# A change to a kernel

A Trainium2 kernel in raw Bass. Each change is traced through the code before it is run; then its result is given, and at the end why.

## The inputs

From the reference program:

~~~python
D_MODEL = 1024
BATCH = 1
SEQ = 128
DEPTH = 2
DEC_BATCH = 1
DEC_SEQ = 512
PAST_LEN = 128
GRID_W = 64
MLA_HEADS = 8
Q_LORA = 384
KV_LORA = 256
QK_NOPE = 64
QK_ROPE = 32
V_HEAD = 64
MLA_W = MLA_HEADS * V_HEAD
SOFTMAX_SCALE = (QK_NOPE + QK_ROPE) ** -0.5
ROPE_BASE = 10000.0
Q_BLOCK = 128
CONV_W = 256
CONV_K = 31
GMLP_W = 256
GMLP_GROUPS = 4
GMLP_CHUNK = 128
POOL_W = 256
POOL_WINDOWS = (2, 4, 8, 16)
POOL_GROUPS = 4
N_BRANCH = 4
D_FF = 2816
FFN_K = 3
NORM_EPS = 1e-6
OFF_KV = Q_LORA
OFF_CONV = OFF_KV + KV_LORA + QK_ROPE
OFF_GMLP = OFF_CONV + 2 * CONV_W
OFF_POOL = OFF_GMLP + 2 * GMLP_W
OFF_GATE = OFF_POOL + POOL_W
D_IN = OFF_GATE + N_BRANCH * D_MODEL
kernel_name = "hybrid_diffusion_parallel_mla_conv_gmlp_pool_step"
~~~

The reference program's inputs, by name, type and shape:

~~~text
x_prompt: float32 [1, 128, 1024]
x_sample: float32 [1, 512, 1024]
cache_ckv: float32 [1, 2, 128, 256]
cache_kpe: float32 [1, 2, 128, 32]
c: float32 [1, 1024]
c_ctx: float32 [1024]
ada_w: float32 [2, 1024, 6144]
ada_b: float32 [2, 6144]
pre_mix_g: float32 [2, 1024]
post_mix_g: float32 [2, 1024]
pre_ffn_g: float32 [2, 1024]
post_ffn_g: float32 [2, 1024]
w_in: float32 [2, 1024, 6048]
b_gate: float32 [2, 4096]
q_norm_g: float32 [2, 384]
w_q_b: float32 [2, 384, 768]
kv_norm_g: float32 [2, 256]
w_kv_b: float32 [2, 256, 1024]
w_o_mla: float32 [2, 512, 1024]
conv_dw: float32 [2, 31, 256]
conv_dw_b: float32 [2, 256]
conv_ln_g: float32 [2, 256]
conv_ln_b: float32 [2, 256]
w_conv_out: float32 [2, 256, 1024]
gmlp_ln_g: float32 [2, 256]
gmlp_ln_b: float32 [2, 256]
gmlp_ws: float32 [2, 4, 128, 128]
gmlp_bs: float32 [2, 4, 128]
w_gmlp_out: float32 [2, 256, 1024]
pool_w: float32 [2, 4, 64, 64]
pool_scale: float32 [2, 256]
w_pool_out: float32 [2, 256, 1024]
w_out: float32 [2, 1024, 1024]
ffn_up: float32 [2, 1024, 5632]
ffn_dw: float32 [2, 3, 5632]
ffn_dw_b: float32 [2, 5632]
ffn_down: float32 [2, 2816, 1024]
~~~

## The kernel

This version passes the check below. Parts that the changes do not touch are left out, as marked.

~~~python
from contextlib import ExitStack
import numpy as np
import concourse.bass as bass
from concourse import mybir
from concourse.alu_op_type import AluOpType as ALU
F32 = mybir.dt.float32
F32R = mybir.dt.float32r
I32 = mybir.dt.int32
ACT = mybir.ActivationFunctionType
AX = mybir.AxisListType
P = 128
DEPTH = 2
# ... lines 13 to 26 left out
FFC = D_FF // P
# ... lines 28 to 43 left out
SLOTS = 4
# ... lines 45 to 124 left out
def trunk_kernel(nc, x_in, cond_in, w_ada, w_lin, w_merge, w_pair, params_in, tables_in, ctx_ckv, ctx_kpe, const_in,
                 y_out, ckv_out, kpe_out):
    with ExitStack() as ctx:
# ... lines 128 to 190 left out
        E0 = A_END + 2 * DC * TOK
        sq = u("sq", E0, 2 * TOK, shape=[2, TOK])
        sq_sum = u("sq_sum", E0 + 2 * TOK, TOK)
        inv_rms = sq_sum
        ada_pre = u("ada_pre", DC * TOK, ADA_MIX * D_MODEL, shape=[ADA_MIX, D_MODEL])
        ada_pre_part = u("ada_pre_part", E0 + 4632, ADA_MIX * P, shape=[ADA_LOADS, 2, ADA_MIX // 2 // ADA_LOADS, P])
        diag_next = u("diag_next", E0 + 3872, NBLK * P, shape=[NBLK, P])
        inv_next = u("inv_next", E0 + 4512, TOK)
        out_sq2 = u("out_sq2", DC * TOK, 2 * TOK, shape=[2, TOK])
        out_xy = u("out_xy", 10 * TOK, TOK)
        out_xy_sum = u("out_xy_sum", 11 * TOK, TOK)
        out_sq2_sum = u("out_sq2_sum", 12 * TOK, TOK)
        inv_up = u("inv_up", 13 * TOK, TOK)
        down_sq2 = u("down_sq2", E0 + 1936, 2 * TOK, shape=[2, TOK])
        down_xy = u("down_xy", E0 + 4512, TOK)
        down_xy_sum = u("down_xy_sum", E0 + 5160, TOK)
        down_sq2_sum = u("down_sq2_sum", E0 + 5808, TOK)
        conv_tmp = u("conv_tmp", E0, 656)
        sum_a = u("sum_a", E0 + 656, PPAD)
        pool_x = u("pool_x", E0 + 5792, PPAD)
        sum_b = u("sum_b", E0 + 6456, PPAD)
        q_raw_lo = u("q_raw_lo", A_END + 4 * TOK, 2 * TOK, F32R, shape=[2, TOK])
        ident_r = u("ident_r", E0 + 4384, P, F32R)
        neg_max = u("neg_max", E0 + 4256, QK + 5, F32R)
        q_rot_hi = u("q_rot_hi", E0 + 3224, 2 * DEC_SEQ, F32R, shape=[2, DEC_SEQ])
        q_rot_lo = [u("q_rot_lo0", E0 + 1320, DEC_SEQ, F32R), u("q_rot_lo1", A_END + 9128, DEC_SEQ, F32R)]
        hx = u("hx", E0 + 1936, 2 * TOK, shape=[2, TOK])
        diag = u("diag", E0 + 3224, NBLK * P, shape=[NBLK, P])
        gate_t = u("gate_t", E0, 2 * TOK, shape=[2, TOK])
        macc = u("macc", E0 + 2 * TOK, TOK)
        mtmp = u("mtmp", E0 + 3 * TOK, TOK)
        ws_t = u("ws_t", E0 + 3872, 4 * P)
        pw = u("pw", E0 + 4512, 10 * P)
        act = u("act", DC * TOK, FFC * TOK, shape=[FFC, TOK])
        F0 = (DC + FFC) * TOK
        up_x = u("up_x", 0, 4 * 648, shape=[4, 648])
        up_y = u("up_y", E0, 4 * CONV_TOK, shape=[4, CONV_TOK])
        up_t = u("up_t", 4 * 648, 2 * CONV_TOK, shape=[2, CONV_TOK])
        hx_up = u("hx_up", F0, 2 * TOK, shape=[2, TOK])
        diag_up = u("diag_up", F0 + 2 * TOK, NBLK * P, shape=[NBLK, P])
        diag_up2 = u("diag_up2", F0 + 2 * TOK + NBLK * P, NBLK * P, shape=[NBLK, P])
        ada_raw = u("ada_raw", E0 + 2584, ADA_TRIO * D_MODEL, shape=[ADA_TRIO, D_MODEL])
        ada_part = u("ada_part", E0 + 2584 + ADA_TRIO * D_MODEL, ADA_TRIO * 2 * P, shape=[2, ADA_TRIO, P])
        a_hi = u("a_hi", F0, 2 * TOK, F32R, shape=[2, TOK])
        a_lo = u("a_lo", F0 + 2 * TOK, 2 * TOK, F32R, shape=[2, TOK])
# ... lines 236 to 242 stand in the diff
        ps = ctx.enter_context(nc.psum_tensor("ps", [P, 8, 512], F32))
        def pset(s):
            return ps[:, 2 * s:2 * s + 2, :]
        def halves(s, lo=0, hi=P):
            return ps[lo:hi, 2 * s:2 * s + 2, 0:HALF]
        def line(s, n, lo=0, hi=P):
            return pset(s).rearrange("p a b -> p (a b)")[lo:hi, 0:n]
        def region(s, g, lo=0, hi=P):
            return ps[lo:hi, 2 * s + g, 0:(SEQ, DEC_SEQ)[g]]
        def two(ap):
            return ap.rearrange("p (a b) -> p a b", a=2)
        def sem(name):
            return ctx.enter_context(nc.semaphore(name))
        const_in_place = sem("const_in_place")
        x_loaded = sem("x_loaded")
        raw_loaded = [sem(f"raw_loaded{s}") for s in range(SLOTS)]
        raw_empty = [sem(f"raw_empty{s}") for s in range(SLOTS)]
        w_split = [sem(f"w_split{s}") for s in range(SLOTS)]
        w_used = [sem(f"w_used{s}") for s in range(SLOTS)]
        set_full = [sem(f"set_full{s}") for s in range(4)]
        set_empty = [sem(f"set_empty{s}") for s in range(4)]
        layer_free = sem("layer_free")
        par_loaded = sem("par_loaded")
        ws_loaded = sem("ws_loaded")
        ada_loaded = sem("ada_loaded")
        ada_pre_loaded = [sem(f"ada_pre_loaded{i}") for i in range(ADA_LOADS)]
        ada_pre_summed = sem("ada_pre_summed")
        inv_ready = sem("inv_ready")
        ada_summed = sem("ada_summed")
        mod_ready = sem("mod_ready")
        conv1_done = sem("conv1_done")
        ctx_loaded = sem("ctx_loaded")
        pw_loaded = sem("pw_loaded")
        pw_used = sem("pw_used")
        cond_tanh = sem("cond_tanh")
        cond_ready = sem("cond_ready")
        sum_ready = sem("sum_ready")
        diag_ready = sem("diag_ready")
        x_new = sem("x_new")
        x_summed = sem("x_summed")
        par_free = sem("par_free")
        tables_loaded = sem("tables_loaded")
        gain_ready = sem("gain_ready")
        yb_ready = sem("yb_ready")
        sq2_ready = sem("sq2_ready")
# ... lines 288 to 324 left out
        a_part = sem("a_part")
        a_ready = sem("a_ready")
# ... lines 327 to 346 left out
        def _(sp):
            sp.dma_start(const[:, :], const_in).then_inc(const_in_place, 16)
            sp.dma_start(cond[:, :, :], cond_in).then_inc(const_in_place, 16)
            def load_linear(L, phase, first_round, rounds):
                with sp.Fori(0, rounds) as r:
                    for s in range(SLOTS):
                        sp.wait_ge(raw_empty[s], ring_round(L, phase, first_round + 1) + r)
                        src = w_lin[bass.ds(L * LIN_BLOCKS + r * SLOTS + (LIN0[phase] + first_round * SLOTS + s), 1)]
                        sp.dma_start(w_raw[:, s, :], src.rearrange("a p n -> (a p) n")).then_inc(raw_loaded[s], 16)
            with sp.Fori(0, DEPTH) as L:
# ... lines 357 to 371 left out
                with sp.Fori(0, DC) as d:
                    at = 0
                    for b, n in enumerate(MERGE_SIZES):
                        s, k = b % SLOTS, b // SLOTS
                        sp.wait_ge(raw_empty[s], ring_round(L, "merge", k + 1) + d * MERGE_ROUNDS)
                        src = w_merge[bass.ds(L * DC + d, 1), :, at * P:(at + n) * P]
                        sp.dma_start(w_raw[:, s, 0:n * P], src.rearrange("a p n -> (a p) n")).then_inc(raw_loaded[s], 16)
# ... lines 379 to 387 left out
        def _(pool):
# ... lines 389 to 391 left out
            def split(L, phase, r, nth, s, n, step=None):
# ... lines 393 to 399 left out
                for t in range(0, n, step):
                    part = slice(t * P, (t + step) * P)
                    last = pool.tensor_tensor(w_lo[:, s, part], w_raw[:, s, part], w_hi[:, s, part], ALU.subtract)
# ... lines 403 to 405 left out
            def split_linear(L, phase, rounds, first=0):
                with pool.Fori(0, rounds - first) as r:
# ... lines 408 to 411 left out
            with pool.Fori(0, DEPTH) as L:
# ... lines 413 to 434 left out
                with pool.Fori(0, DC) as d:
# ... lines 436 to 441 left out
        def _(pe):
# ... lines 443 to 464 left out
            def first_group(L, phase, rhs, k_wait, together=DC):
# ... lines 466 to 482 left out
                for s in range(4):
                    for k in range(together, DC):
# ... lines 485 to 490 left out
                        elif s == 3:
# ... lines 492 to 500 left out
            def sum_over_partitions(L, phase, s, k, n, src=sq_sum):
                begin(L, phase, s, k)
                pe.wait_ge(sum_ready, n)
                for b in range(NBLK):
                    last = pe.matmul(ps[:, 2 * s, b:b + 1], src[:, BLOCK_COL[b]:BLOCK_COL[b] + P], ones[:, 0:1],
                                     start=True, stop=True)
                last.then_inc(set_full[s], 1)
            def spread(L, phase, s, k, n, src=diag):
                begin(L, phase, s, k)
                pe.wait_ge(diag_ready, n)
                pe.matmul(ps[:, 2 * s, 0:P], ones, src[:, 0, :], start=True, stop=True)
                pe.matmul(ps[:, 2 * s + 1, :], ones, src[:, 1:NBLK, :].rearrange("p a b -> p (a b)"),
                          start=True, stop=True).then_inc(set_full[s], 1)
            def output_sums(L, phase, n_sum, n_diag, xy, sq2, src):
# ... lines 515 to 522 left out
                spread(L, phase, 2, 0, n_diag + 1, src)
# ... lines 524 to 547 left out
            with pe.Fori(0, DEPTH) as L:
# ... lines 549 to 711 left out
                for h in range(HEADS):
# ... lines 713 to 729 left out
                    elif h % 2 == 0:
# ... lines 731 to 752 left out
                with pe.Fori(0, DC) as d:
# ... lines 754 to 783 left out
                first_group(L, "up", h_part, lambda k: pe.wait_ge(h_ready, L * 2 * DC + (DC + k + 1)))
                def up_step(i, trio=None, ada_set=0):
                    for j in range(4):
                        pe.wait_ge(set_empty[j], set_use(L, "up", j, 1) + i)
                        if trio is not None and j == ada_set:
                            ada(trio, j)
                        product(L, "up", i * 2, j, two_blocks(j), h_part, used=(2 * j - 1) % SLOTS)
                with pe.Fori(0, 3) as r:
                    up_step(r * 3 + 1, late_trio(L, 2) + r * 2, 1)
                    up_step(r * 3 + 2, late_trio(L, 3) + r * 2, 3)
                    up_step(r * 3 + 3)
                up_step(10, late_trio(L, 8), 1)
                def down_chunk(pass_, chunk, nth, slot, n, start, stop):
                    pe.wait_ge(w_split[slot], ring_round(L, "down", 1) + nth)
                    pe.wait_ge(a_ready, L * (2 * FFC) + chunk + 1)
                    for s in range(4):
                        if start:
                            begin(L, "down", s, pass_)
                        hi, lo = a_part_of(n, True), a_part_of(n, False)
                        whi, wlo = w_hi[:, slot, s * P:(s + 1) * P], w_lo[:, slot, s * P:(s + 1) * P]
                        for i, (w, a) in enumerate(((whi, hi), (whi, lo), (wlo, hi))):
                            for j in range(2):
                                last = pe.matmul(ps[:, 2 * s + j, 0:HALF], w, a[:, j * HALF:(j + 1) * HALF],
                                                 start=(start and i == 0), stop=(stop and i == 2))
                        if stop:
                            last.then_inc(set_full[s], 1)
                    if not stop:
                        last.then_inc(w_used[slot], 1)
                def last_chunks(q, first):
                    end = (q + 1) * FFC - 1
                    for s in range(4):
                        for n in range(first, end + 1):
                            slot = n % SLOTS
                            pe.wait_ge(w_split[slot], ring_round(L, "down", 1) + n // SLOTS)
                            pe.wait_ge(a_ready, L * (2 * FFC) + n + 1)
                            hi, lo = a_part_of(n, True), a_part_of(n, False)
                            whi, wlo = w_hi[:, slot, s * P:(s + 1) * P], w_lo[:, slot, s * P:(s + 1) * P]
                            for i, (w, a) in enumerate(((whi, hi), (whi, lo), (wlo, hi))):
                                for j in range(2):
                                    last = pe.matmul(ps[:, 2 * s + j, 0:HALF], w, a[:, j * HALF:(j + 1) * HALF],
                                                     start=False, stop=(n == end and i == 2))
                            if n == end:
                                last.then_inc(set_full[s], 1)
                            elif s == 3:
                                last.then_inc(w_used[slot], 1)
                for q in range(2):
# ... lines 830 to 838 stand in the diff
                        last_chunks(0, LAST4 + 2)
                last_chunks(1, FFC + LAST4)
                output_sums(L, "tail", L * NSUM + 4, L * NDIAG + 5, down_xy_sum, down_sq2_sum, diag)
        @block.scalar
        def _(ac):
            def full(L, phase, s, k):
                ac.wait_ge(set_full[s], set_use(L, phase, s, k + 1))
            def square(dst, src, L, n, first, i=0):
                ac.wait_ge(sq_used, L * SQ_LAYER + (n + (1 if first else 0)) + i)
                ac.activation(dst, src, ACT.Square).then_inc(sq_ready, 1)
            def release_after_square(s, L, n, i=0):
                ac.wait_ge(sq_ready, L * SQ_LAYER + (n + 1) + i)
                ac.sem_inc(set_empty[s], 1)
            def chunk(t, k):
                return t[:, bass.ds(k, 1), :].rearrange("p a b -> p (a b)")
            def keep_inv_rms(L, phase, s, k, n, dst):
                full(L, phase, s, k)
                for c0, m, g in REGIONS:
                    last = ac.activation(dst[:, c0:c0 + m], region(s, g), ACT.Copy)
                last.then_inc(inv_ready, 1)
                ac.wait_ge(inv_ready, n)
                ac.sem_inc(set_empty[s], 1)
            def next_h(L, phase, k, n, n_inv, hx, inv):
                keep_inv_rms(L, phase, 1, k, n_inv, inv)
                for c in range(DC):
                    ac.wait_ge(t_ready, n * DC + (c + 1))
                    for c0, m, g in REGIONS:
                        last = ac.activation(h_hi[:, c, c0:c0 + m], hx[:, c % 2, c0:c0 + m], ACT.Identity, bias=mod_b[:, c, g:g + 1])
                    last.then_inc(hi_ready, 1)
            def output_tile(s, c, L, n, first=False):
                ac.activation(yb[:, c, 0:SAMPLE0], ps[:, 2 * s, 0:SAMPLE0], ACT.Copy, scale=mod_g[:, c, 0:1])
                ac.activation(yb[:, c, SAMPLE0:HALF], ps[:, 2 * s, SAMPLE0:HALF], ACT.Copy, scale=mod_g[:, c, 1:2])
                ac.activation(yb[:, c, HALF:TOK], ps[:, 2 * s + 1, 0:HALF], ACT.Copy, scale=mod_g[:, c, 1:2]).then_inc(yb_ready, 1)
                square(two(sq[:, s % 2, :]), halves(s), L, n, first)
                release_after_square(s, L, n)
            def square_of_scaled(c, buf, n):
                ac.wait_ge(sq2_used, n)
                ac.wait_ge(yb_ready, n + 1)
                ac.activation(buf[:, c % 2, :], yb[:, c, :], ACT.Square).then_inc(sq2_ready, 1)
            for s in range(4):
                ac.sem_inc(set_empty[s], 1)
            ac.sem_inc(layer_free, 1)
            ac.wait_ge(const_in_place, 32)
            ac.activation(cond_t[:, :, :], cond[:, :, :], ACT.Tanh, scale=0.5).then_inc(cond_tanh, 1)
            def load_ada(L, n, i=0):
                row = L * (2 * ADA) + (ADA_MIX + n * ADA_TRIO) + i * ADA_TRIO
                ac.dma_start(ada_raw[:, :, :], w_ada[bass.ds(row, ADA_TRIO)].rearrange("a p n -> p a n")).then_inc(ada_loaded, 16)
            def keep_ada(s, dst, t=0, n=ADA_TRIO):
                at = HALF + 2 * t
                return ac.activation(dst.rearrange("p a b -> p (a b)"), ps[:, 2 * s, at:at + 2 * n], ACT.Copy)
# ... lines 889 to 898 left out
            ac.activation(mod[:, 0:ADA_MIX, :].rearrange("p a b -> p (a b)"), ps[:, 0, 0:2 * ADA_MIX], ACT.Copy).then_inc(mod_ready, 1)
            ac.wait_ge(mod_ready, 1)
            ac.sem_inc(set_empty[0], 1)
            with ac.Fori(0, DEPTH) as L:
# ... lines 903 to 911 left out
                for t in range(QC + KVC):
                    s = tile_done(t)
                    dst = qa[:, t, :] if t < QC else kv_raw[:, t - QC, :]
                    ac.activation(two(dst), halves(s), ACT.Copy).then_inc(p1_copied, 1)
# ... lines 916 to 921 left out
                ac.activation(two(kpe_raw[64:P, 0:TOK]), halves(s, 64, P), ACT.Copy).then_inc(set_empty[s], 1)
# ... lines 923 to 933 left out
                for c in range(2):
# ... lines 935 to 937 left out
                    ac.activation(two(br[:, 4 + c, :]), halves(s), ACT.Copy).then_inc(set_empty[s], 1)
# ... lines 939 to 942 left out
                    ac.activation(pool_x[:, EDGE:EDGE + SEQ], ps[:, 2 * s, 0:SEQ], ACT.Copy)
                    ac.activation(pool_x[:, p0:p0 + in_first], ps[:, 2 * s, SAMPLE0:HALF], ACT.Copy)
                    ac.activation(pool_x[:, p0 + in_first:p0 + DEC_SEQ], ps[:, 2 * s + 1, 0:DEC_SEQ - in_first], ACT.Copy)\
# ... lines 946 to 955 left out
                def expanded_q(h):
# ... lines 957 to 960 left out
                    ac.activation(q_raw_hi[0:QK, hd, SAMPLE0:SAMPLE0 + DEC_SEQ], region(s, 1, 0, QK), ACT.Copy)
                    ac.activation(q_raw_hi[0:QK, hd, 0:SEQ], region(s, 0, 0, QK), ACT.Copy)
                    ac.activation(q_rot_hi[0:QK_NOPE, hd, :], region(s, 1, 0, QK_NOPE), ACT.Copy).then_inc(q_part, 1)
                def rotated_q(h):
                    hd = h % 2
                    ac.wait_ge(q_sum, L * HEADS + h + 1)
                    ac.activation(q_rot_hi[QK_NOPE:QK, hd, :], hx[64:96, 0, 0:DEC_SEQ], ACT.Copy)
                    ac.activation(q_rot_lo[hd][0:QK_NOPE, :], q_raw_lo[0:QK_NOPE, hd, SAMPLE0:SAMPLE0 + DEC_SEQ], ACT.Copy).then_inc(q_hi_ready, 1)
                def expanded_k(p):
                    s = attn_full(("k", p))
                    for hd in range(2):
                        ac.activation(k_hi[0:QK_NOPE, hd, :], line(s, NKEY, 64 * hd, 64 * hd + 64), ACT.Copy).then_inc(k_ready, 1)
                def expanded_v(p):
                    s = attn_full(("v", p))
                    ac.activation(v_sum[p % 2][:, :, 0:3:2, :], line(s, NKEY).rearrange("p (b a d) -> p b a d", b=6, a=2), ACT.Copy)\
                        .then_inc(set_empty[s], 1)
                def shift_kept(h):
                    hd = h % 2
                    s = attn_full(("t", h))
                    ac.activation(q_rot_hi[QK:QK + 1, hd, :], ps[QK:QK + 1, 2 * s, :], ACT.Copy)
                    ac.activation(q_raw_hi[QK:QK + 1, hd, SAMPLE0:SAMPLE0 + DEC_SEQ], ps[QK:QK + 1, 2 * s, :], ACT.Copy)
                    ac.activation(q_raw_hi[QK:QK + 1, hd, 0:SEQ], ps[QK:QK + 1, 2 * s + 1, 0:SEQ], ACT.Copy).then_inc(set_empty[s], 1)
# ... lines 983 to 986 left out
                def sums_kept(h):
                    s = attn_full(("o", h))
                    lo = 64 - 64 * (h % 2)
                    ac.activation(sums_t[0:64, :], line(s, HALF, lo, lo + 64), ACT.Copy)
                    ac.activation(sums_t[64:P, :], line(s, TOK, lo, lo + 64)[:, HALF:TOK], ACT.Copy).then_inc(sums_ready, 1)
                def pool_scaled(c):
                    s = attn_full(("pool", c))
                    ac.activation(two(br[:, 8 + c, :]), halves(s), ACT.Copy, scale=par[:, PCOL["pool_scale"] + c:PCOL["pool_scale"] + c + 1])\
# ... lines 995 to 1000 left out
                for h in range(HEADS):
# ... lines 1002 to 1010 left out
                    if h == HEADS - 2:
                        s = attn_full(("c", 0))
                        ac.activation(conv_tok[:, 0:NBLK - 1, :].rearrange("p b n -> p (b n)"), line(s, 1024), ACT.Copy).then_inc(set_empty[s], 1)
                        s = attn_full(("c", 1))
                        ac.activation(conv_tok[:, NBLK - 1, :], line(s, 256), ACT.Copy).then_inc(set_empty[s], 1)
# ... lines 1016 to 1033 left out
                        last.then_inc(conv_pre, 1)
                convolution_branch()
                ac.wait_ge(attn_ready, (L + 1) * HEADS + 1)
                ac.wait_ge(qkv_out, (L + 1) * 32)
                for n, c in enumerate(SPLIT_ORDER):
                    if n == BRANCH_SPLIT[2]:
                        ac.wait_ge(conv_silu, (L + 1) * 2)
                        load_ada(L, 0)
                    ac.activation(br_hi[:, c, :], br[:, c, :], ACT.Copy).then_inc(br_part, 1)
                ac.wait_ge(br_ready, (L + 1) * 10)
                def merge_step(d):
                    for b, (s, k) in enumerate((s, k) for s, k, branch in MERGE_PLAN if branch is None):
                        ac.wait_ge(set_full[s], set_use(L, "merge", s, k + 1) + d * 2)
                        ac.sem_inc(w_used[GATE_LAST_SLOT[b]], 1)
                        if b == 3:
                            load_ada(L, 1, d)
                            keep_ada(s, mod[:, bass.ds(d * ADA_TRIO + ADA, ADA_TRIO), :]).then_inc(mod_ready, 1)
                        if b == 0:
                            ac.wait_ge(merge_sum, (L * DC + d) + 1)
                        elif b >= 2:
                            ac.wait_ge(set_empty[b], set_use(L, "merge", b, 1) + d * 2 + 1)
                        ac.activation(two(gate_t[:, b % 2, :]), halves(s), ACT.Tanh, scale=0.5, bias=half_gate[:, bass.ds(d + BRANCHES[b] * DC, 1)])\
                            .then_inc(gate_ready, 1)
                        ac.wait_ge(gate_ready, (L * DC + d) * 4 + (b + 1))
                        ac.sem_inc(set_empty[s], 1)
                    ac.wait_ge(merge_sum, (L * DC + d) + 2)
                    dst = mg_hi[:, d, :] if isinstance(d, int) else chunk(mg_hi, d)
                    ac.activation(dst, macc[:, :], ACT.Copy, scale=0.5).then_inc(mg_part, 1)
                with ac.Fori(0, DC) as d:
                    merge_step(d)
                ac.wait_ge(mg_ready, (L + 1) * DC)
                ac.wait_ge(gain_ready, 2 * L + 1)
                for i in range(2):
                    for j in range(4):
                        full(L, "out", j, i)
                        if j == 3:
                            ac.sem_inc(w_used[SLOTS - 1], 1)
                        if i == 1 and j == 0:
                            load_ada(L, ADA_TRIOS + 1)
                            keep_ada(j, mod[:, FFC:ADA, :], 0, 2)
                            keep_ada(j, mod[:, 2:3, :], 2, 1).then_inc(mod_ready, 1)
                        c = 4 * i + j
                        output_tile(j, c, L, SQ_OUT + c)
                        square_of_scaled(c, out_sq2, L * 2 * DC + c)
                keep_inv_rms(L, "gap2", 2, 0, L * NINV + 3, inv_rms)
                next_h(L, "gap2", 1, L * 2 + 1, L * NINV + 4, hx_up, inv_up)
# ... lines 1080 to 1088 stand in the diff
                        if j == ada_set and keep is not None:
                            if keep == "rows":
                                load_ada(L, ADA_TRIOS + trio[0] + 1, trio[1])
                                keep_ada(j, mod[:, bass.ds(row, ADA_TRIO), :]).then_inc(mod_ready, 1)
                            else:
                                keep_ada(j, mod[:, FFC - 1:FFC, :], 0, 1)
                                keep_ada(j, mod[:, 0:2, :], 1, 2).then_inc(mod_ready, 1)
                        if j % 2 == 0:
                            ac.wait_ge(up_conv, L * FFC + (q + 1) + i * 2)
                        s0 = 2 + SEQ + 2
                        ac.activation(up_x[:, j, 2:2 + SEQ], ps[:, 2 * j, 0:SEQ], ACT.Copy)
                        ac.activation(up_x[:, j, s0:s0 + HALF - SAMPLE0], ps[:, 2 * j, SAMPLE0:HALF], ACT.Copy)
                        ac.activation(up_x[:, j, s0 + HALF - SAMPLE0:s0 + DEC_SEQ], ps[:, 2 * j + 1, 0:HALF], ACT.Copy).then_inc(up_copied, 1)
                        ac.wait_ge(up_copied, L * (2 * FFC) + (j + 1) + i * 4)
                        ac.sem_inc(set_empty[j], 1)
                        def col(name, tap=0):
                            at = PCOL[name] + tap * 2 * FFC + j
                            return par[:, i * 4 + at:i * 4 + at + 1] if isinstance(i, int) else par[:, bass.ds(i * 4 + at, 1)]
                        if first and j == 0:
                            ac.wait_ge(up_padded, L + 1)
                        if not first and j % 2 == 0:
                            ac.wait_ge(act_ready, L * FFC + (q - 1) + i * 2)
                        ac.activation(up_y[:, j, :], up_x[:, j, 2:2 + CONV_TOK], ACT.Identity, scale=col("ffn_dw", 1), bias=col("ffn_dw_b"))\
# ... lines 1112 to 1129 stand in the diff
                    up_step(r * 3 + 2, keep="rows", row=r * (2 * ADA_TRIO) + 2 * ADA_TRIO, trio=(2, r * 2), ada_set=3)
                    up_step(r * 3 + 3)
                up_step(FFC // 2 - 1, last=True, keep="last", ada_set=1)
                def outputs(q):
                    for s in range(4):
                        full(L, "down", s, q)
                        if s == 3:
                            ac.sem_inc(w_used[((q + 1) * FFC - 1) % SLOTS], 1)
# ... lines 1138 to 1145 stand in the diff
                hi_part(FFC, 0)
                hi_part(FFC + 1, 1)
                ac.wait_ge(gain_ready, 2 * L + 2)
                outputs(0)
                for k in range(2, 2 + SLOTS):
                    hi_part(FFC + k, k)
                    square_of_scaled(k - 2, down_sq2, L * 2 * DC + DC + k - 2)
                with ac.Fori(1, (FFC - 2) // SLOTS - 1) as i:
                    for k in range(2, 2 + SLOTS):
                        hi_part(FFC + k, i * SLOTS + k, i)
                for n in range(FFC + LAST4, 2 * FFC):
                    hi_part(n, n - FFC)
                outputs(1)
                ac.sem_inc(layer_free, 1)
                keep_inv_rms(L, "tail", 2, 0, L * NINV + 5, inv_rms)
        @block.vector
        def _(dv):
            def full(L, phase, s, k):
                dv.wait_ge(set_full[s], set_use(L, phase, s, k + 1))
            def chunk(t, k):
                return t[:, bass.ds(k, 1), :].rearrange("p a b -> p (a b)")
            def add_square(sums, b, L, n, i=0):
                dv.wait_ge(sq_ready, L * SQ_LAYER + (n + 1) + i)
                dv.tensor_tensor(sums[:, :], sums[:, :], sq[:, b, :], ALU.add).then_inc(sq_used, 1)
                dv.drain()
            def inverse_root(src, scale):
                dv.tensor_scalar(var_e, src, scale, EPS, ALU.mult, ALU.add)
                dv.drain()
                dv.tensor_scalar(rstd.bitcast(I32), var_e.bitcast(I32), -0.5, 1597463007.0, ALU.mult, ALU.add)
                dv.drain()
                for _ in range(3):
                    dv.tensor_tensor(nw_a, rstd, rstd, ALU.mult)
                    dv.drain()
                    dv.scalar_tensor_tensor(out=nw_b, in0=nw_a, scalar=-0.5, in1=var_e, op0=ALU.mult, op1=ALU.mult)
                    dv.drain()
                    dv.scalar_tensor_tensor(out=rstd, in0=nw_b, scalar=1.5, in1=rstd, op0=ALU.add, op1=ALU.mult)
                    dv.drain()
            def diagonals(dst):
                dv.tensor_tensor(dst[:, :, :], ident[:, None, :].broadcast_to([P, NBLK, P]),
                                 rstd[:, :, None].broadcast_to([P, NBLK, P]), ALU.mult).then_inc(diag_ready, 1)
            def rms(L, phase, s, k, width, dst):
                full(L, phase, s, k)
                inverse_root(ps[:, 2 * s, 0:NBLK], 1.0 / width)
                dv.sem_inc(set_empty[s], 1)
                diagonals(dst)
            def output_norms(L, phase, dst, dst_next):
# ... lines 1192 to 1255 left out
            def next_h(L, n, n_inv, hx, inv):
# ... lines 1257 to 1263 left out
                for c in range(DC + 1):
# ... lines 1265 to 1272 left out
                    if c >= 1:
                        dv.wait_ge(hi_ready, n * DC + c)
                        for c0, m, g in REGIONS:
                            last = dv.scalar_tensor_tensor(out=h_lo[:, c - 1, c0:c0 + m], in0=hx[:, (c - 1) % 2, c0:c0 + m],
                                                           scalar=mod_b[:, c - 1, g:g + 1], in1=h_hi[:, c - 1, c0:c0 + m],
                                                           op0=ALU.add, op1=ALU.subtract)
# ... lines 1279 to 1282 left out
            def statistics(src):
                for b in range(NBLK):
                    dv.bn_stats(bn[:, b, :], src(b))
# ... lines 1286 to 1291 left out
            def standardise(dst, src):
                for b in range(NBLK):
                    dv.tensor_scalar(dst[:, b, :], src(b), mean_var[:, b, 0:1], rstd[:, b:b + 1], ALU.subtract, ALU.mult)
# ... lines 1295 to 1327 left out
            for L in range(DEPTH):
# ... lines 1329 to 1372 left out
                for hd in range(2):
                    dv.tensor_tensor(k_lo[QK_NOPE:QK, hd, :], kpe, k_hi[QK_NOPE:QK, hd, :], ALU.subtract)
# ... lines 1375 to 1395 left out
                def pool_means(c):
# ... lines 1397 to 1405 left out
                    for c0, m, g in REGIONS:
                        p0 = EDGE + (SEQ + EDGE) * g
                        dv.scalar_tensor_tensor(out=br[:, 8 + c, c0:c0 + m], in0=sum_a[:, p0:p0 + m], scalar=inv_window[:, c:c + 1],
                                                in1=pool_x[:, p0:p0 + m], op0=ALU.mult, op1=ALU.subtract)
# ... lines 1410 to 1452 left out
                def rotated(h):
# ... lines 1454 to 1456 left out
                    for c0, m, g in REGIONS:
                        dv.tensor_tensor(q_raw_lo[0:QK, hd, c0:c0 + m], region(s, g, 0, QK), q_raw_hi[0:QK, hd, c0:c0 + m], ALU.subtract)
# ... lines 1459 to 1464 left out
                def rotated_rest(h):
                    hd = h % 2
                    dv.wait_ge(q_hi_ready, L * HEADS + h + 1)
                    dv.tensor_tensor(q_rot_lo[hd][QK_NOPE:QK, :], hx[64:96, 0, 0:DEC_SEQ], q_rot_hi[QK_NOPE:QK, hd, :], ALU.subtract)\
                        .then_inc(q_ready, 1)
                def keys_rest(p):
                    s = attn_full(("k", p))
                    dv.wait_ge(k_ready, L * HEADS + 2 * p + 2)
                    for hd in range(2):
                        last = dv.tensor_tensor(k_lo[0:QK_NOPE, hd, :], line(s, NKEY, 64 * hd, 64 * hd + 64), k_hi[0:QK_NOPE, hd, :], ALU.subtract)
# ... lines 1475 to 1504 left out
                for h in range(HEADS - 1):
# ... lines 1506 to 1514 left out
                    elif h < 4:
# ... lines 1516 to 1538 left out
                for n, c in enumerate(SPLIT_ORDER):
# ... lines 1540 to 1550 left out
                    dv.tensor_tensor(br_lo[:, c, :], br[:, c, :], br_hi[:, c, :], ALU.subtract).then_inc(br_ready, 1)
                def merge_step(d):
                    for b, (s, k) in enumerate((s, k) for s, k, branch in MERGE_PLAN if branch is not None):
                        if b == 1:
                            ada(ada_trio(L, 1) + d)
                        dv.wait_ge(set_full[s], set_use(L, "merge", s, k + 1) + d * 2)
                        dv.sem_inc(w_used[BRANCH_LAST_SLOT[b]], 1)
                        dv.wait_ge(gate_ready, (L * DC + d) * 4 + (b + 1))
                        dst = macc if b == 0 else mtmp
                        dv.scalar_tensor_tensor(out=two(dst[:, :]), in0=two(gate_t[:, b % 2, :]), scalar=1.0, in1=halves(s),
                                                op0=ALU.add, op1=ALU.mult).then_inc(set_empty[s], 1)
                        dv.drain()
                        if b:
                            last = dv.tensor_tensor(macc[:, :], macc[:, :], mtmp[:, :], ALU.add)
                            if b == 3:
                                last.then_inc(merge_sum, 1)
                            dv.drain()
                    dv.wait_ge(mg_part, L * DC + d + 1)
                    dv.scalar_tensor_tensor(out=chunk(mg_lo, d), in0=macc[:, :], scalar=0.5, in1=chunk(mg_hi, d),
                                            op0=ALU.mult, op1=ALU.subtract).then_inc(mg_ready, 1)
                    dv.drain()
                with dv.Fori(0, DC) as d:
                    merge_step(d)
                dv.wait_ge(mod_ready, mods(L, ADA_TRIOS))
                output_gain(MOD_MIX_G, ADA_MIX, "post_mix_g")
                dv.sem_inc(gain_ready, 1)
                ada(late_trio(L, 1))
                next_mod(L, mods(L, ADA_TRIOS), MOD_FFN, ADA, "pre_ffn_g")
                clear_sums(out_xy_sum, out_sq2_sum)
                for c in range(DC):
                    cross(c, L, L * 2 * DC + c, out_xy)
                    add_square(sq_sum, c % 2, L, SQ_OUT + c)
                    if c == DC - 1:
                        dv.sem_inc(sum_ready, 1)
                    add_products(c, L, L * 2 * DC + c, out_xy, out_xy_sum, out_sq2, out_sq2_sum)
                dv.sem_inc(sum_ready, 1)
                output_norms(L, "gap2", diag_up, diag_up2)
                next_h(L, L * 2 + 1, L * NINV + 4, hx_up, inv_up)
                for j in range(4):
                    dv.memset(up_x[:, j, 0:2], 0.0)
                    dv.memset(up_x[:, j, 2 + SEQ:4 + SEQ], 0.0)
                    dv.memset(up_x[:, j, 2 + CONV_TOK - 2:4 + CONV_TOK], 0.0)
                dv.drain()
                dv.sem_inc(up_padded, 1)
                def up_step(i, last_step=False, trio=None, before=0):
                    for q in range(2):
                        if trio is not None and q == before:
                            ada(trio)
# ... lines 1599 to 1607 stand in the diff
                                j = 2 * q + v
                                last = dv.scalar_tensor_tensor(out=up_y[:, j, :], in0=up_x[:, j, 1 + tap:1 + tap + CONV_TOK], scalar=col("ffn_dw", v, tap),
                                                               in1=up_y[:, j, :], op0=ALU.mult, op1=ALU.add)
                            if tap == 0:
                                dv.drain()
# ... lines 1613 to 1619 stand in the diff
                        dst = act[:, 2 * i + q, :] if isinstance(i, int) else chunk(act, i * 2 + q)
                        for c0, m, g in REGIONS:
                            at = c0 + 2 * g
                            last = dv.scalar_tensor_tensor(out=dst[:, c0:c0 + m], in0=up_t[:, q, at:at + m], scalar=0.5,
                                                           in1=up_y[:, 2 * q + 1, at:at + m], op0=ALU.mult, op1=ALU.mult)
                        last.then_inc(act_ready, 1)
# ... lines 1626 to 1640 stand in the diff
                clear_sums(down_xy_sum, down_sq2_sum)
                dv.wait_ge(mod_ready, mods(L, 2 * ADA_TRIOS))
                output_gain(MOD_FFN_G, 2 * ADA - ADA_G, "post_ffn_g")
                dv.sem_inc(gain_ready, 1)
                dv.sem_inc(par_free, 1)
                for n in range(LAST4, FFC):
                    lo_part(n, n)
                lo_part(FFC, 0)
                lo_part(FFC + 1, 1)
                for s in range(4):
                    add_square(sq_sum, s % 2, L, SQ_DOWN + s)
                for k in range(2, 2 + SLOTS):
                    c = k - 2
                    lo_part(FFC + k, k)
                    cross(c, L, L * 2 * DC + DC + c, down_xy)
                    add_products(c, L, L * 2 * DC + DC + c, down_xy, down_xy_sum, down_sq2, down_sq2_sum)
                with dv.Fori(1, (FFC - 2) // SLOTS - 1) as i:
                    for k in range(2, 2 + SLOTS):
                        lo_part(FFC + k, i * SLOTS + k, i)
                for n in range(FFC + LAST4, 2 * FFC):
                    lo_part(n, n - FFC)
                for c in range(4, DC):
                    cross(c, L, L * 2 * DC + DC + c, down_xy)
                    add_square(sq_sum, c % 2, L, SQ_DOWN + c)
                    if c == DC - 1:
                        dv.sem_inc(sum_ready, 1)
                    add_products(c, L, L * 2 * DC + DC + c, down_xy, down_xy_sum, down_sq2, down_sq2_sum)
                dv.sem_inc(sum_ready, 1)
                output_norms(L, "tail", diag, diag_next)
            dv.wait_ge(inv_ready, DEPTH * NINV + 1)
            for c in range(DC):
                update_x(c).then_inc(x_new, 1)
                dv.drain()
def _tiles(w, cols):
    n_l, k, _ = w.shape
    t = np.stack([w[:, :, c:c + P] for c in cols], 1)
    return t.reshape(n_l, len(cols), k // P, P, P).transpose(0, 1, 3, 2, 4)
def _blocks(t):
    n_l, n, _, k, _ = t.shape
    return t.reshape(n_l, n, P, k // TILES, WBLK).transpose(0, 1, 3, 2, 4).reshape(n_l, -1, P, WBLK)
def _first_group(b, first):
    n_l = b.shape[0]
    g = b[:, first:first + 8].reshape(n_l, 4, 2, P, TILES, P).transpose(0, 2, 4, 3, 1, 5).reshape(n_l, 8, P, WBLK)
    return np.concatenate([b[:, :first], g, b[:, first + 8:]], 1)
def _columns(v):
    return v.reshape(v.shape[0], -1, P).transpose(0, 2, 1)
# ... lines 1687 to 1737 left out
        after = ada[n + 1, :ADA_MIX] if n + 1 < ld else np.zeros_like(ada[0, :ADA_MIX])
# ... lines 1739 to 1787 left out
~~~

## The check

Each version is built for the chip and then run in the instruction-level simulator with its race detector on. The run must end, and the outputs must be finite and agree with the reference within bounds. A version can fail by a data race, a semaphore race, a deadlock, NaN or inf, wrong values, a read of memory that it has not written, or a refusal by the build. The simulator fills memory that was never written with NaN and refuses most reads of bytes that still belong to an earlier tile.

## Change 1, to the kernel above

~~~diff
--- before.py
+++ after.py
@@ -236,7 +236,7 @@
         b_hi = u("b_hi", F0 + 4 * TOK, 2 * TOK, F32R, shape=[2, TOK])
         b_lo = u("b_lo", E0 + 3224, 2 * TOK, F32R, shape=[2, TOK])
         def a_part_of(n, hi):
-            spare = (FFC, FFC + 1, 2 * FFC - 3, 2 * FFC - 2)
+            spare = (2, 3, FFC, FFC + 1, 2 * FFC - 3, 2 * FFC - 2)
             if n in spare:
                 return (b_hi if hi else b_lo)[:, spare.index(n) % 2, :]
             return (a_hi if hi else a_lo)[:, n % 2, :]
@@ -830,9 +830,11 @@
                     c0 = q * FFC
                     for k in (0, 1):
                         down_chunk(q, c0 + k, (c0 + k) // SLOTS, (c0 + k) % SLOTS, c0 + k, k == 0, False)
-                    with pe.Fori(0, (FFC - 6) // SLOTS) as i:
+                    for k in range(2, 6):
+                        down_chunk(q, c0 + k, (c0 + k) // SLOTS, (c0 + k) % SLOTS, c0 + k, False, False)
+                    with pe.Fori(1, (FFC - 6) // SLOTS) as i:
                         for k in range(2, 6):
-                            down_chunk(q, i * SLOTS + (c0 + k), i + (c0 + k) // SLOTS, (c0 + k) % SLOTS, c0 + k, False, False)
+                            down_chunk(q, i * SLOTS + (c0 + k), i + (c0 + k) // SLOTS, (c0 + k) % SLOTS, c0 + k + SLOTS, False, False)
                     if q == 0:
                         for k in (LAST4, LAST4 + 1):
                             down_chunk(q, k, k // SLOTS, k % SLOTS, k, False, False)
@@ -1080,9 +1082,9 @@
                 def up_step(i, first=False, last=False, keep=None, row=None, trio=None, ada_set=0):
                     for j in range(4):
                         q = j // 2
-                        if last and j == 3:
-                            hi_part(0, 0)
-                            hi_part(1, 1)
+                        if last and j % 2 == 0:
+                            hi_part(j, j)
+                            hi_part(j + 1, j + 1)
                         ac.wait_ge(set_full[j], set_use(L, "up", j, 1) + i)
                         if last and j == 3:
                             ac.sem_inc(w_used[SLOTS - 1], 1)
@@ -1112,18 +1114,18 @@
                             .then_inc(up_mid, 1)
                         if j % 2 == 1:
                             if last and j == 3:
-                                hi_part(2, 2)
+                                hi_part(4, 4)
                             ac.wait_ge(up_conv, L * FFC + (q + 3) + i * 2)
                             ac.activation(up_t[:, q, :], up_y[:, 2 * q, :], ACT.Tanh, scale=0.5).then_inc(up_tanh, 1)
                 def hi_part(n, k, i=0):
-                    if isinstance(i, int) and n in (FFC + 2, FFC + 3, 2 * FFC - 1):
+                    if isinstance(i, int) and n in (4, 5, FFC + 2, FFC + 3, 2 * FFC - 1):
                         ac.wait_ge(w_used[(n - 4) % SLOTS], ring_round(L, "down", (n - 4) // SLOTS + 2))
-                    elif n >= 2 and n not in (FFC, FFC + 1, 2 * FFC - 3, 2 * FFC - 2):
+                    elif (n >= 4 or not isinstance(i, int)) and n not in (FFC, FFC + 1, 2 * FFC - 3, 2 * FFC - 2):
                         ac.wait_ge(w_used[(n - 2) % SLOTS], ring_round(L, "down", (n - 2) // SLOTS + 2) + i)
                     if n < FFC:
                         ac.wait_ge(act_ready, L * FFC + (n + 1) + i * SLOTS)
                     src = act[:, k, :] if isinstance(k, int) else chunk(act, k)
-                    ac.activation(a_part_of(n, True), src, ACT.Copy).then_inc(a_part, 1)
+                    ac.activation(a_part_of(n if isinstance(i, int) else n + SLOTS, True), src, ACT.Copy).then_inc(a_part, 1)
                 up_step(0, first=True)
                 with ac.Fori(0, 3) as r:
                     up_step(r * 3 + 1, keep="rows", row=r * (2 * ADA_TRIO) + ADA_TRIO, trio=(1, r * 2), ada_set=1)
@@ -1138,8 +1140,7 @@
                         output_tile(s, 4 * q + s, L, SQ_DOWN + 4 * q + s, q == 0 and s == 0)
                         if q == 1:
                             square_of_scaled(DC // 2 + s, down_sq2, L * 2 * DC + DC + DC // 2 + s)
-                for k in range(3, 2 + SLOTS):
-                    hi_part(k, k)
+                hi_part(5, 5)
                 with ac.Fori(1, (FFC - 2) // SLOTS) as i:
                     for k in range(2, 2 + SLOTS):
                         hi_part(k, i * SLOTS + k, i)
@@ -1599,9 +1600,9 @@
                         def col(name, v, tap=0):
                             at = PCOL[name] + tap * 2 * FFC + 2 * q + v
                             return par[:, i * 4 + at:i * 4 + at + 1] if isinstance(i, int) else par[:, bass.ds(i * 4 + at, 1)]
-                        if last_step and q == 1:
-                            lo_part(0, 0)
-                            lo_part(1, 1)
+                        if last_step:
+                            lo_part(2 * q, 2 * q)
+                            lo_part(2 * q + 1, 2 * q + 1)
                         dv.wait_ge(up_mid, L * (2 * FFC) + (2 * q + 2) + i * 4)
                         for tap in (0, 2):
                             for v in range(2):
@@ -1613,7 +1614,7 @@
                         last.then_inc(up_conv, 1)
                         dv.drain()
                         if last_step and q == 1:
-                            lo_part(2, 2)
+                            lo_part(4, 4)
                         dv.wait_ge(up_tanh, L * FFC + (q + 1) + i * 2)
                         dv.scalar_tensor_tensor(out=up_t[:, q, :], in0=up_t[:, q, :], scalar=1.0, in1=up_y[:, 2 * q, :], op0=ALU.add, op1=ALU.mult)
                         dv.drain()
@@ -1626,15 +1627,15 @@
                 def lo_part(n, k, i=0):
                     dv.wait_ge(a_part, L * 2 * FFC + (n + 1) + i * SLOTS)
                     src = act[:, k, :] if isinstance(k, int) else chunk(act, k)
-                    dv.tensor_tensor(a_part_of(n, False), src, a_part_of(n, True), ALU.subtract).then_inc(a_ready, 1)
+                    m = n if isinstance(i, int) else n + SLOTS
+                    dv.tensor_tensor(a_part_of(m, False), src, a_part_of(m, True), ALU.subtract).then_inc(a_ready, 1)
                 up_step(0, trio=late_trio(L, 2))
                 with dv.Fori(0, 3) as r:
                     up_step(r * 3 + 1, trio=late_trio(L, 3) + r * 2, before=1)
                     up_step(r * 3 + 2)
                     up_step(r * 3 + 3, trio=late_trio(L, 4) + r * 2)
                 up_step(FFC // 2 - 1, last_step=True)
-                for k in range(3, 2 + SLOTS):
-                    lo_part(k, k)
+                lo_part(5, 5)
                 with dv.Fori(1, (FFC - 2) // SLOTS - 1) as i:
                     for k in range(2, 2 + SLOTS):
                         lo_part(k, i * SLOTS + k, i)
~~~

### Trace

1. Inventory, in diff order.
 - `a_part_of`: `spare` gains 2 and 3, so chunks 2 and 3 go to `b_hi`/`b_lo`.
 - PE down loop: trip 0 is peeled. The loop starts at 1 and its buffer argument is `c0 + k + SLOTS`.
 - ACT `up_step`: on the last step, `hi_part(0..1)` comes at j=0, `hi_part(2..3)` at j=2, and `hi_part(4,4)` after `up_y` at j=3.
 - ACT `hi_part`: new wait conditions on `w_used`; in a loop the buffer is taken for n+SLOTS.
 - ACT tail: only `hi_part(5,5)` stands before the loop.
 - DVE `up_step`: `lo_part(2q)` and `lo_part(2q+1)` per q, and `lo_part(4,4)` after the convolution.
 - DVE `lo_part`: buffer index `m`; tail `lo_part(5,5)`.

2. Buffer map. FFC = 2816/128 = 22, so `spare` = (2, 3, 22, 23, 41, 42), with index mod 2 = 0,1,0,1,0,1. Chunks 22, 23, 41 and 42 keep their old halves. The new cases are 2→b0 and 3→b1. Chunks 0 and 1 take a0 and a1, 4→a0, 5→a1, and the rest go by parity.

3. Do all three engines agree on the buffer of each chunk?
 - PE peeled: q=0 gives n=2,3 (b) and 4,5 (a); q=1 gives 24..27 (a).
 - PE loop `Fori(1, 4)`: q=0 template 6..9 serves chunks 6..17, and q=1 template 28..31 serves 28..39. All are in a, with parity kept.
 - ACT loop q=0: i=1..4, `a_part_of(n + SLOTS)` = 6..9, chunks 6..21.
 - DVE loop: i=1..3, chunks 6..17, `m` = 6..9. The following `range(LAST4, FFC)` has integer i, so m=n.
 - The line defining LAST4 is left out. Chunk 17 ending the loops fits LAST4 = 18, and 40..43 fits `range(FFC + LAST4, 2 * FFC)`.
 - In q=1 the looped calls use `FFC+k` = 24..27, shifted to 28..31, still a. The three sides match.

4. Weight slots and rounds in the peeled PE trip: `(c0 + k) // SLOTS`, `(c0 + k) % SLOTS`. At i=0 the old expression was `i + (c0 + k) // SLOTS`, so the values are the same. Trips 1..3 keep their chunk, nth and slot arguments. Each chunk is still executed once.

5. Reuse waits on ACT.
 - Chunk 4 writes a0, last read by chunk 0. `n in (4, 5, ...)` waits `w_used[0]` at round (0)//4+2 = 2, chunk 0's release in the same formula as the others.
 - Chunk 5 waits `w_used[1]` for chunk 1.
 - Chunk 6 is n=2, i=1 in the loop. `not isinstance(i, int)` makes the elif true, giving `w_used[0]`, round 2+1, which is chunk 4. Correct: a0 was last read by 4.
 - Chunk 7 waits for 5. Middle trip i=3, n=4: chunk 16 waits `w_used[2]`, round 0+2+3, which is chunk 14. Last, n=5, i=4: chunk 21 waits for 19.
 - Chunks 24 and 25 wait for 20 and 21. In the q=1 loop n=24, i=1 is chunk 28 and waits for 26. Tail: 40 waits 38; 41 and 42 have no wait; 43 waits 39.

6. Chunks 2 and 3 have no `w_used` wait. The b halves have no earlier reader in this layer's down phase, and none is needed. Does chunk 22 then overwrite b0 while chunk 2 is still being read? ACT has by then passed the wait for chunk 19, and the Trainium skill, on TensorE, says MATMULs complete in program order, so chunk 2 is finished. DVE reads b0 in `lo_part(2)`, which precedes chunk 2's matmuls through `a_ready`. Closed.

7. What else lives in `b_lo`, words E0+3224 to E0+4504, during the last up step?
 - `up_y` ends below: 4·CONV_TOK with CONV_TOK = 644 (pad memset at CONV_TOK..CONV_TOK+4 inside width 648) is 2576.
 - `ada_raw` starts at E0+2584 with 3·1024 words, ends at E0+5656, and does overlap. Its last load is at step 8: `ADA_TRIOS + trio[0] + 1` with trio (2, 4). DVE consumes it at step 9, `up_step(r * 3 + 3, trio=late_trio(L, 4) + r * 2)` with r=2, late trio 8.
 - Step 10 has `keep="last"`, which only copies PSUM and issues no load. PE's ada at step 10 is fed from `ada_part`, beginning at E0+5656, if its left-out body follows the names.
 - The DVE read at step 9 and the `b_lo` write at step 10 are on one in-order engine with drains between. No conflict.

8. What lives in `b_hi`, F0+4·TOK to F0+6·TOK, words 21760 to 23040? Formerly it was first written after the up products; now ACT writes it at j=2 of step 10, while PE still reads `h_hi`/`h_lo` for sets 2 and 3. Where those operands lie is on lines left out. A_END is left out too. If they lay over words 21760 to 23040 this would be a race. `b_lo` was placed away in the E0 area rather than directly after `b_hi`, which suggests the region after `b_hi` was not considered free. This place stays open on unseen lines, leaning safe.

9. Earlier writes of a0 and a1, now at j=0: the a_hi area holds `hx_up`, and a_lo holds `diag_up` and `diag_up2`. All were last read before h was ready, long before step 10. The `act_ready` wait for n=0..5 needs steps 0..2 only, and `act` chunks 0..5 are not rewritten in the up phase.

10. Can the new order deadlock in step 10?
 - ACT: hi0, hi1, j=0, j=1, then tanh on `up_conv` for q=0. DVE: lo0, lo1 (need a_part 1 and 2, issued first on ACT), `up_mid`, convolution. No cycle.
 - ACT j=2: hi2, hi3 need nothing from DVE q=1. DVE q=1: lo2, lo3, then `up_mid` for j=2,3.
 - ACT j=3: `w_used[3]` increment, copy, `sem_inc(set_empty[3])`, `up_y` with `up_mid`, then hi4 waiting for chunk 0. PE chunk 0 needs all four sets empty (released above), `w_split` of slot 0, and `a_ready` 1 (lo0, done). It ends with `w_used[0]`.
 - DVE convolves q=1, then lo4 waits a_part 5. ACT next waits `up_conv` for q=1, incremented before lo4. Then tanh, the DVE product, hi5/lo5. Everything advances.

11. Counter order: ACT increments `a_part` for 0,1,2,3,4,5, and DVE increments `a_ready` in the same sequence, so `L*2*FFC + n + 1` still names chunk n. Each DVE `lo_part` reads a hi half that ACT overwrites only after the matmuls of that chunk. Totals per layer stay 44, one call per chunk. Both semaphores keep one incrementing engine.

12. Operand legality: the same Copy and subtract forms on SBUF F32R halves, which chunks 22 and 23 already use. `hi_part` and `lo_part` are defined before `up_step` is first called, so the earlier call sites resolve. Tensors do not grow.

13. Weighing. Buffer choice, rounds, counters and progress all close. The riskiest access is ACT's write of `b_hi` for chunks 2 and 3 beside PE's reads of h; it rests on left-out lines. The `b_lo` overlap with `ada_raw` is closed by `up_step(r * 3 + 3, trio=late_trio(L, 4) + r * 2)`. A pass is forecast; the alternative would be a data race at `b_hi`.

Verdict before the run: it passes the check (chance of passing: 84 in 100).

### Result

The version passed the check.

## Why change 1 passed

A near version failed with a data race:

~~~text
RaceCondition: Single-core race (core 0)
WRITE(b_hi_134) without proper synchronization with prior op READ(b_hi_134) which is PE instruction #6045, but this WRITE is only synchronized with PE instructions through #6026.
Prior Instruction I-5249 :  PE Matmult out=[dt.float32@ps_set+3072:[[4096, 128], [1, 320]]] in=[dt.float32r@b_hi_134_set:[[1280, 128], [1, 320]], dt.float32r@w_hi_53_set+1408:[[2048, 128], [1, 128]]] start_tensor_calc=False stop_tensor_calc=False tile_size=(128, 128) tile_position=(0, 0) 
[cut]
~~~

From that version to this one:

~~~diff
--- before.py
+++ after.py
@@ -831,7 +831,9 @@
                     for k in (0, 1):
                         down_chunk(q, c0 + k, (c0 + k) // SLOTS, (c0 + k) % SLOTS, c0 + k, k == 0, False)
-                    with pe.Fori(0, (FFC - 6) // SLOTS) as i:
+                    for k in range(2, 6):
+                        down_chunk(q, c0 + k, (c0 + k) // SLOTS, (c0 + k) % SLOTS, c0 + k, False, False)
+                    with pe.Fori(1, (FFC - 6) // SLOTS) as i:
                         for k in range(2, 6):
-                            down_chunk(q, i * SLOTS + (c0 + k), i + (c0 + k) // SLOTS, (c0 + k) % SLOTS, c0 + k, False, False)
+                            down_chunk(q, i * SLOTS + (c0 + k), i + (c0 + k) // SLOTS, (c0 + k) % SLOTS, c0 + k + SLOTS, False, False)
                     if q == 0:
                         for k in (LAST4, LAST4 + 1):
@@ -1119,10 +1121,10 @@
                     if isinstance(i, int) and n in (4, 5, FFC + 2, FFC + 3, 2 * FFC - 1):
                         ac.wait_ge(w_used[(n - 4) % SLOTS], ring_round(L, "down", (n - 4) // SLOTS + 2))
-                    elif n >= 4 and n not in (FFC, FFC + 1, 2 * FFC - 3, 2 * FFC - 2):
+                    elif (n >= 4 or not isinstance(i, int)) and n not in (FFC, FFC + 1, 2 * FFC - 3, 2 * FFC - 2):
                         ac.wait_ge(w_used[(n - 2) % SLOTS], ring_round(L, "down", (n - 2) // SLOTS + 2) + i)
                     if n < FFC:
                         ac.wait_ge(act_ready, L * FFC + (n + 1) + i * SLOTS)
                     src = act[:, k, :] if isinstance(k, int) else chunk(act, k)
-                    ac.activation(a_part_of(n, True), src, ACT.Copy).then_inc(a_part, 1)
+                    ac.activation(a_part_of(n if isinstance(i, int) else n + SLOTS, True), src, ACT.Copy).then_inc(a_part, 1)
                 up_step(0, first=True)
                 with ac.Fori(0, 3) as r:
@@ -1626,5 +1628,6 @@
                     dv.wait_ge(a_part, L * 2 * FFC + (n + 1) + i * SLOTS)
                     src = act[:, k, :] if isinstance(k, int) else chunk(act, k)
-                    dv.tensor_tensor(a_part_of(n, False), src, a_part_of(n, True), ALU.subtract).then_inc(a_ready, 1)
+                    m = n if isinstance(i, int) else n + SLOTS
+                    dv.tensor_tensor(a_part_of(m, False), src, a_part_of(m, True), ALU.subtract).then_inc(a_ready, 1)
                 up_step(0, trio=late_trio(L, 2))
                 with dv.Fori(0, 3) as r:
~~~

The weak place is a loop body whose Python index `n` is fixed while the chunk moves. Chunks 2 and 3 moved to `b_hi`, so a body traced with n=2 would send chunks 6, 10, 14 and 18 there too, and the guard `n >= 4` would give them no `w_used` wait.

In the passing version `a_part_of(n if isinstance(i, int) else n + SLOTS, True)` sends looped chunks to `a_hi`. `(n >= 4 or not isinstance(i, int))` makes chunk 6 wait for chunk 4, the previous reader of that half.

The near version lacks both. Its ACT wait for chunk 5 covers PE only through chunk 1, then chunk 6 writes `b_hi` half 0. The message names a PE read of that half with `w_hi_53_set+1408`, which is slot 2, output tile 3 (1024 + 384), and output `ps_set+3072`, bank 6. That fits chunk 2. #6045 is 19 after #6026, and the 19th matmul of a chunk is exactly this one if only matmuls are counted. The pair chunk 6 over chunk 2 is therefore likely; the message does not name the chunk.

The deciding rule comes from the code and message: a half may be rewritten only after a wait covering its last PE reader. The peeled PE trip and DVE's `m` keep the three engines on one half.

The trace in hindsight. Steps 3 and 5 decided it: step 3 matched the halves on three engines, and step 5 found the `not isinstance(i, int)` wait, chunk 6 on `w_used[0]` at round 3, released by chunk 4. That is the protection the near version lacks. Recounted: chunk 16 waits for 14 at round 5, chunk 21 for 19, `b_hi` spans words 21760 to 23040, `b_lo` ends at E0+4504. Step 8 rested on left-out lines and named the place as open; the simulator pass settles that doubt for the simulator only. Step 3 inferred LAST4 = 18 and step 7 the body of `ada`, both left out. Step 13 ranked the `b_hi` doubt of step 8 above the loop-template risk that the near run shows.

To carry over. When a double buffer's index rule gains exceptions for early chunks, evaluate both the buffer choice and the reuse wait with the Python index that each hardware loop body is traced with, and compare the result for the first looped chunk on every engine.
